# A change to a kernel

A Trainium2 kernel in raw Bass. Each change is traced through the code before it is run; then its result is given, and at the end why.

## The inputs

From the reference program:

~~~python
D_MODEL = 1024
BATCH = 1
SEQ = 128
DEPTH = 2
DEC_BATCH = 1
DEC_SEQ = 1024
PAST_LEN = 128
GRID_W = 64
CHUNK = 64
EPS = 1e-6
HEAD_DIM = 64
D_MIX = D_MODEL
HG_W = D_MIX // 4
SSD_W = D_MIX // 2
RET_W = D_MIX - HG_W - SSD_W
HG_HEADS = HG_W // HEAD_DIM
HG_DK = HEAD_DIM
HG_DV = HEAD_DIM
SSD_HEADS = SSD_W // HEAD_DIM
SSD_P = HEAD_DIM
SSD_N = 64
SSD_GROUPS = 2
SSD_CONV = 3
SSD_CONV_CH = SSD_W + 2 * SSD_GROUPS * SSD_N
RET_HEADS = RET_W // HEAD_DIM
RET_DK = HEAD_DIM
RET_DV = HEAD_DIM
RET_BWD_OFFSET = 0.5
ROPE_BASE = 10000.0
HG_COLS = 5 * HG_W
SSD_COLS = SSD_W + SSD_CONV_CH + 2 * SSD_HEADS
RET_COLS = 4 * RET_W
D_IN = HG_COLS + SSD_COLS + RET_COLS
N_EXPERTS = 16
EC_CAPACITY_FACTOR = 2
D_EXPERT = 512
kernel_name = "hybrid_diffusion_ctx_prefix_step"
_drawn_inputs = setup_inputs
def setup_inputs(seed: int = 0) -> dict:
    key = jax.random.key(seed)
    ks = iter(jax.random.split(key, 32))
    f32 = jnp.float32
    def nrm(shape, scale):
        return jax.random.normal(next(ks), shape, f32) * scale
    L, D = DEPTH, D_MODEL
    dt0 = jnp.exp(jax.random.uniform(next(ks), (L, 2, SSD_HEADS), f32, math.log(1e-3), math.log(1e-1)))
    a0 = jax.random.uniform(next(ks), (L, 2, SSD_HEADS), f32, 1.0, 16.0)
    return {
        "x_prompt": nrm((BATCH, SEQ, D), 1.0),
        "x_sample": nrm((DEC_BATCH, DEC_SEQ, D), 1.0),
        "state_hgrn": nrm((DEC_BATCH, L, 2, HG_HEADS, HG_DK, HG_DV), 0.5),
        "state_ssd": nrm((DEC_BATCH, L, 2, SSD_HEADS, SSD_N, SSD_P), 0.5),
        "state_ret": nrm((DEC_BATCH, L, 2, RET_HEADS, RET_DK, RET_DV), 0.5),
        "c": nrm((DEC_BATCH, D), 1.0),
        "c_ctx": nrm((D,), 1.0),
        "norm1_g": 1.0 + nrm((L, D), 0.02),
        "norm2_g": 1.0 + nrm((L, D), 0.02),
        "final_g": 1.0 + nrm((D,), 0.02),
        "w_ada": nrm((L, D, 6 * D), D ** -0.5),
        "b_ada": nrm((L, 6 * D), 0.02),
        "w_in": nrm((L, D, D_IN), D ** -0.5),
        "w_out": nrm((L, D_MIX, D), D_MIX ** -0.5),
        "hg_lb": nrm((L, 2, HG_W), 1.0),
        "hg_norm_g": 1.0 + nrm((L, HG_W), 0.02),
        "ssd_conv_w": nrm((L, SSD_CONV, SSD_CONV_CH), SSD_CONV ** -0.5),
        "ssd_conv_b": nrm((L, SSD_CONV_CH), 0.02),
        "ssd_dt_bias": dt0 + jnp.log(-jnp.expm1(-dt0)),
        "ssd_a_log": jnp.log(a0),
        "ssd_d": 1.0 + nrm((L, SSD_HEADS), 0.1),
        "ssd_norm_g": 1.0 + nrm((L, SSD_W), 0.02),
        "ret_norm_g": 1.0 + nrm((L, RET_W), 0.02),
        "w_router": nrm((L, D, N_EXPERTS), D ** -0.5),
        "w_gate": nrm((L, N_EXPERTS, D, D_EXPERT), D ** -0.5),
        "w_up": nrm((L, N_EXPERTS, D, D_EXPERT), D ** -0.5),
        "w_down": nrm((L, N_EXPERTS, D_EXPERT, D), D_EXPERT ** -0.5),
    }
def setup_inputs(seed=0):
    import zlib
    import numpy as np
    out = dict(_drawn_inputs(seed))
    spreads = {}
    factors = {'state_hgrn': 8.0,
     'state_ret': 2.705,
     'final_g': 7.878,
     'hg_norm_g': 13.807,
     'ssd_norm_g': 8.226,
     'ret_norm_g': 14.285,
     'norm2_g': 2.903}
    for name, (base, spread) in spreads.items():
        noise = np.random.default_rng([zlib.crc32(name.encode()), seed]).standard_normal(out[name].shape)
        drawn = base * np.exp(spread * noise) if base else spread * noise
        out[name] = jnp.asarray(drawn.astype(out[name].dtype))
    for name, factor in factors.items():
        out[name] = (out[name] * factor).astype(out[name].dtype)
    return out
~~~

## The kernel

This version passes the check below. Parts that the changes do not touch are left out, as marked.

~~~python
import math
from contextlib import ExitStack
import numpy as np
import concourse.bass as bass
from concourse import mybir
F32 = mybir.dt.float32
U8 = mybir.dt.uint8
U32 = mybir.dt.uint32
ALU = mybir.AluOpType
ACT = mybir.ActivationFunctionType
AX = mybir.AxisListType.X
P = 128
D = 1024
DC = D // P
# ... lines 15 to 18 left out
NT = T // P
# ... lines 20 to 24 left out
NE = 16
# ... lines 26 to 30 left out
A_EARLY = 2 * D
M_STEP = 2 * D // (NT - 1)
# ... lines 33 to 36 left out
C_ID, C_ONE = 0, 128
C_TRI = 256
# ... lines 39 to 45 stand in the diff
C_N = C_SIN + NT * 64
HB, RB, SB = (6, 0), (0, 2), (2, 4)
def shape_constants():
# ... lines 49 to 56 left out
    for lev in range(NL):
        half = P >> (lev + 1)
        mid = t // (2 * half) * 2 * half + half
        masks[:, lev] = (r // (2 * half) == t // (2 * half)) & ((r < mid) != (t < mid))
    for d in range(2):
        for h in range(4):
            lg = math.log1p(-(2.0 ** (-5.0 - 0.5 * d - h)))
            c[:, C_RM + h * P:C_RM + (h + 1) * P] += np.exp(lg * np.abs(t - r)) * ((r <= t) if d == 0 else (r >= t))
# ... lines 65 to 71 left out
    for tile in range(NT):
        tok = np.arange(P) + (tile - 1) * P
        ang = np.concatenate([(tok // GRID_W)[:, None] * inv, (tok % GRID_W)[:, None] * inv], 1)
        co, si = (np.cos(ang), np.sin(ang)) if tile else (np.ones_like(ang), np.zeros_like(ang))
# ... lines 76 to 82 stand in the diff
    def __init__(self, k, start=1):
        self.k, self.start = k, start
    def by(self, n, i=None):
        return n * self.k + ((i - self.k if i is not None else 0) + self.start)
    def before(self, n):
        return n * self.k + (1 - self.k)
def trunk(nc, x_prompt, x_sample, state_hgrn, state_ssd, state_ret, c, c_ctx, norm1_g, norm2_g, final_g,
# ... lines 90 to 93 left out
    with ctx:
# ... lines 95 to 104 left out
        cst = sb("cst", [P, C_N])
        lev_mask = sb("lev_mask", [P, NL, P], U8)
        ident = cst[:, C_ID:C_ID + P]
        ones = cst[:, C_ONE:C_ONE + P]
        tri = cst[:, C_TRI:C_TRI + 4 * P].rearrange("p (j t) -> p j t", j=4)
# ... lines 110 to 117 left out
        scale2 = sb("scale2", [P, NT, DC])
        shift2 = sb("shift2", [P, NT, DC])
        head_row = sb("head_row", [P, 40])
        w_r = sb("w_r", [P, DC, NE])
# ... lines 122 to 124 left out
        dtee = sb("dtee", [P, NT, 16])
        etot = sb("etot", [P, NT, 16])
# ... lines 127 to 133 stand in the diff
            def take(*shape):
                n = int(np.prod(shape))
                assert at[0] + n <= WORK, (at[0], n, WORK)
                v = work[:, at[0]:at[0] + n]
                at[0] += n
                if len(shape) > 1:
                    names = "abcd"[:len(shape)]
                    v = v.rearrange(f"p ({' '.join(names)}) -> p {' '.join(names)}", **dict(zip(names, shape)))
                return v
            return take
        bank = ctx.enter_context(nc.psum_tensor("bank", [P, 8, 512], F32))
        signals, sem = {}, {}
        def by(name, n, i=None):
            return signals[name].by(n, i)
        def before(name, n):
            return signals[name].before(n)
        W_BLOCKS = {"A": [(W_Q, 512)], "B": [(W_F, 512)], "G": [(W_G, 256), (W_DT, 16)], "U": [(W_X, 768)],
                    "V": [(W_RV, 512)], "Z": [(W_Z, 512)], "K": [(W_RQ, 512)]}
        p_w, W_SEM = {}, {}
        take = carve()
# ... lines 154 to 167 left out
        gate_row = work[:, WORK - 4 * D:WORK].rearrange("p (a b c) -> p a b c", a=2, b=2)
        take = carve(DC * (512 + 512 + 272))
# ... lines 170 to 175 left out
        take = carve(W_END + 10 * (NT + 1) * HD)
        a_slab0 = [take(DC, 512) for _ in range(4)]
        take = carve()
# ... lines 179 to 183 left out
        take = carve(W_END)
# ... lines 185 to 191 left out
        take = carve(W_END + 10 * (NT + 1) * HD)
# ... lines 193 to 198 left out
        take = carve(S_END)
# ... lines 200 to 208 left out
        take = carve(S_END)
# ... lines 210 to 233 left out
        take = carve()
# ... lines 235 to 237 left out
        take = carve(DC * (512 + 512 + 272))
# ... lines 239 to 244 left out
        take = carve(S_END)
# ... lines 246 to 249 left out
        r_x1 = take(D)
        r_xn = take(D)
# ... lines 252 to 257 stand in the diff
        LISTS = 96
        e_wg = [take(DC, DE) for _ in range(2)]
# ... lines 260 to 285 left out
        take = carve()
# ... lines 287 to 293 left out
        def arrive(eng):
            eng.drain().then_inc(phase_end, 1)
        def barrier(eng, l, ph):
            arrive(eng)
            meet(eng, l, ph)
        def meet(eng, l, ph):
            eng.wait_ge(phase_end, (l * NPH + ph) * 5)
            eng.sem_inc(tick, 1)
        class Link:
            def __init__(self, eng, name, n):
                self.eng, self.name, self.n, self.i = eng, name, n, 0
            def __call__(self, ins, last=False, steps=1):
                self.i += steps
                ins.then_inc(sem[self.name], steps)
                if last:
                    assert self.i == signals[self.name].k, (self.name, self.i)
                else:
                    self.eng.wait_ge(sem[self.name], by(self.name, self.n, self.i))
                return ins
            def hold(self, ins):
                self(ins)
# ... lines 315 to 321 stand in the diff
            "h_lv": 8, "h_lc": 8, "h_dS": 2, "h_oe": 2, "h_qe": 1, "h_st": 48,
            "z_in": 16, "u_mm": 1, "u_ev": 1, "z_mm": 3, "z_eZ": 1, "z_eK": 1, "z_eV": 1, "z_st": 32,
            "l_dt": 18, "l_bex": 1, "l_dec0": 1,
            "l_cv": 4, "l_silu": 1, "l_rope": 4, "l_rkb": 1, "l_v": 2, "l_wt": 3, "l_sum": 36, "l_row": 16, "l_ex": 3, "l_T": 2, "l_ev3": 1,
            "l_ev4": 2, "l_BC": 1, "l_ar": 1, "l_pe": 1, "l_at": 2, "l_oS": 1, "l_oeR": 1, "l_oeS": 1,
            "l_dS": 4, "l_incA": 1, "l_incD": 2, "l_qe": 1, "l_qc": 1, "l_st": 48,
# ... lines 328 to 334 stand in the diff
            "e_xta": 1, "e_gu": 4, "e_sg": 4, "e_h": 4, "e_dn": 3, "e_y": 3, "e_sc": 16, "e_scp": 64,
        }
# ... lines 337 to 352 left out
        def halves(v, level, second):
            half = P >> (level + 1)
            lead = " ".join("xyz"[:len(v.shape) - 2])
            w = v.rearrange(f"p {lead} (n two i) -> p {lead} n two i", two=2, i=half)
            return w[(slice(None),) * (len(v.shape) - 1) + (slice(None), int(second), slice(None))]
        def crossed(pair, half, part=slice(0, P), c=slice(0, 2 * P)):
            v = pair[part]
            return bass.AP(v.tensor, v.offset + c.start, [list(v.ap[0]), [2 * half, (c.stop - c.start) // (2 * half)], [2 * P + half, 2], [1, half]])
        def opposite(tot, first, half):
            m = 2 * P // half
            v = tot[:, first:, :]
            return bass.AP(v.tensor, v.offset + 1, [list(v.ap[0]), [2, m // 2], [m - 1, 2], [0, half]])
        def tile_rows(t):
            return bass.ds(t * P, P)
        MIX = (0,) + tuple(range(NT - 1, 0, -1))
# ... lines 368 to 380 left out
        def _(sp):
# ... lines 382 to 387 left out
            def load_w_in(l, tags):
                for tag in tags:
                    o = 0
                    for c0, w in W_BLOCKS[tag]:
                        sp.dma_start(p_w[tag][:, :, o:o + w], w_in[l].rearrange("(c p) n -> p c n", p=P)[:, :, c0:c0 + w]).then_inc(sem[W_SEM[tag]], 16)
# ... lines 393 to 423 left out
            def load_slab(l, t, m, i):
# ... lines 425 to 429 left out
                c0 = A_EARLY + (2 * t + i) * M_STEP
                sp.dma_start(p_slab, w_ada[l].rearrange("(p c) n -> p c n", c=DC)[:, :, c0:c0 + M_STEP]).then_inc(sem["m_in"], 16)
# ... lines 432 to 465 left out
            def load_res(l, t, n):
                sp.wait_ge(sem["r_x1"], before("r_x1", n))
                sp.sem_inc(tick, 1)
                sp.dma_start(r_x, residual_rows(l, t)).then_inc(sem["r_x_in"], 16)
            def store_sum(t, n):
                sp.wait_ge(sem["r_x1"], by("r_x1", n))
                sp.sem_inc(tick, 1)
                sp.dma_start(x_d[tile_rows(t), :], r_x1).then_inc(sem["r_xst"], 16)
            def store_normed(t, n):
                sp.wait_ge(sem["r_xn"], by("r_xn", n))
                sp.sem_inc(tick, 1)
                sp.dma_start(xn_d[tile_rows(t), :], r_xn).then_inc(sem["r_nst"], 16)
# ... lines 478 to 495 left out
            def load_vectors(l):
# ... lines 497 to 506 left out
                sp.dma_start(w_r[:, :, :], w_router[l].rearrange("(c p) e -> p c e", p=P)).then_inc(sem["a_rows_in"], 16)
# ... lines 508 to 514 left out
            sp.dma_start(cst[:, :], const_f).then_inc(const_in, 16)
# ... lines 516 to 530 left out
            for l in range(DEPTH):
# ... lines 532 to 571 left out
                barrier(sp, l, 2)
# ... lines 573 to 603 left out
                barrier(sp, l, 3)
# ... lines 605 to 611 left out
                for j in range(1, NT):
                    n = l * NT + j + 1
                    load_res(l, MIX[j], n)
                    store_sum(MIX[j - 1], n - 1)
                    if j + 3 < NT:
                        load_mix(l, j + 3)
# ... lines 618 to 627 stand in the diff
                    for i in range(4):
                        load_early(nl, i)
# ... lines 630 to 632 left out
                meet(sp, l, 5)
# ... lines 634 to 646 left out
                barrier(sp, l, 6)
# ... lines 648 to 658 left out
        def _(pe):
            def turn(out, in_, k=P):
                return pe.transpose(out, in_, cst[0:k, C_ID:C_ID + k])
            def condition_rows(i, m):
                pe.wait_ge(sem["m_in"], by("m_in", m, 16 + 16 * i))
                c0 = 256 * i
                for ch in range(DC):
                    g = ch % 4
                    mm = pe.matmul(bank[32 * g:32 * g + 32, 2, c0:c0 + M_STEP], cond_wide[:, ch, :], p_slab[:, ch, :], start=(ch < 4), stop=(ch >= 4))
# ... lines 668 to 690 left out
            def turn_rows(n):
                pe.wait_ge(sem["e_xg"], by("e_xg", n))
                for q in range(2):
                    for i in range(4):
                        mm = turn(bank[:, q, i * P:(i + 1) * P], e_x[:, (4 * q + i) * P:(4 * q + i + 1) * P])
                    mm.then_inc(sem["e_xT"], 1)
                for ch in range(DC):
                    mm = turn(bank[:, 2, ch * CAP_P:(ch + 1) * CAP_P], e_xp[0:CAP_P, ch * P:(ch + 1) * P], CAP_P)
# ... lines 699 to 712 left out
            def down(n, m, p):
                pe.wait_ge(sem[f"e_d{p}"], by(f"e_d{p}", m))
                def token_rows(bk, c0):
                    for f in range(FC):
                        pe.wait_ge(sem["e_h"], by("e_h", n, f + 1))
                        mm = pe.matmul(bank[:, bk, :], e_h[:, f, 0:CAP_S], e_wd[p][:, f, c0:c0 + 512], start=(f == 0), stop=(f == FC - 1))
                    mm.then_inc(sem["e_dn"], 1)
                token_rows(3, 0)
                for f in range(FC):
                    for g in range(4):
                        mm = pe.matmul(bank[32 * g:32 * g + CAP_P, 6, 0:Q], e_h[:, f, CAP_S:], e_wd[p][:, f, Q * g:Q * (g + 1)],
# ... lines 724 to 730 stand in the diff
                if t + 1 < NT:
                    pe.wait_ge(sem["s_b"], by("s_b", l + 1, 2 * (NT - 1 - t)))
                pe.wait_ge(sem["r_o"], before("r_o", n))
                q = r_qe2[j % 2]
                for b in range(4):
                    for h in range(2):
                        for d, st in ((0, st_f[:, t]), (1, st_b[:, t + 1])):
# ... lines 738 to 743 stand in the diff
                mm.then_inc(sem["r_i2"], 1)
            def turn_y(n):
                pe.wait_ge(sem["r_y"], by("r_y", n))
                pe.wait_ge(sem["r_yt"], before("r_yt", n))
                for half in range(2):
                    for i in range(4):
# ... lines 750 to 773 stand in the diff
            def early_columns(l):
                _, slabs, er = early_buffers(l)
                def columns(i):
                    pe.wait_ge(sem["a_er"], by("a_er", l + 1, i + 1))
                    for b in range(4):
                        mm = pe.matmul(bank[:, 7, 8 * i + 2 * b:][:, 0:2], er[:, i, b * P:(b + 1) * P], cst[:, C_PICK:C_PICK + 2], start=True, stop=True)
# ... lines 780 to 792 left out
            for l in range(DEPTH):
# ... lines 794 to 797 left out
                barrier(pe, l, 1)
# ... lines 799 to 809 left out
                for t in range(NT):
# ... lines 811 to 837 left out
                    def grams(i):
                        bk, half = 4 if i % 2 == 0 else 6, 1 << (i - 1) if i else 0
# ... lines 840 to 904 left out
                barrier(pe, l, 2)
# ... lines 906 to 917 left out
                pe.matmul(bank[:, 4, 0:144], ones, la_all[:, :, :], start=True, stop=True).then_inc(sem["l_sum"], 1)
# ... lines 919 to 922 left out
                turn(bank[0:NT * 16 - P, 5, P:2 * P], sums[:, P:NT * 16]).then_inc(sem["l_sum"], 1)
# ... lines 924 to 928 left out
                for t in range(NT):
# ... lines 930 to 963 left out
                    for i in range(4):
                        for half in range(2):
                            mm = pe.matmul(bank[rows(half), 2, i * HD:(i + 1) * HD], l_rkb[:, i * P + half * HD:][:, :HD], l_rv[:, (i % 2) * P + half * HD:][:, :HD],
# ... lines 967 to 988 left out
                barrier(pe, l, 3)
                pe.wait_ge(sem["r_w_in"], by("r_w_in", nl))
                project(l * NT + 1, 0)
                inter(l, 1)
                project(l * NT + 1, 1)
                for i in range(4):
                    pe.wait_ge(sem["a_diag"], by("a_diag", nl, i + 1))
                    if i >= 2:
                        pe.wait_ge(sem["a_rowcp"], by("a_rowcp", nl, i - 1))
                    elif i == 1:
                        pe.wait_ge(sem["r_o"], by("r_o", l * NT + 2, 2))
                    for half in range(2):
                        mm = pe.matmul(bank[:, (3, 1)[i % 2] + half, :], ones, s_diag[i][:, 4 * half:4 * half + 4, :], start=True, stop=True)
                    mm.then_inc(sem["a_rowmm"], 1)
                pe.wait_ge(sem["a_rowcp"], by("a_rowcp", nl))
                inter(l, 2)
                for j in range(1, NT):
# ... lines 1006 to 1023 stand in the diff
                    mm = turn(bank[0:LISTS, 1, i * P:(i + 1) * P], k_lg[:, i, :])
                mm.then_inc(sem["k_aT"], 1)
# ... lines 1026 to 1029 left out
                for i in range(2):
                    mm = turn(bank[:, 0, i * LISTS:(i + 1) * LISTS], k_t[:, i, :], LISTS)
                mm.then_inc(sem["k_T"], 1)
                barrier(pe, l, 5)
# ... lines 1034 to 1045 left out
                barrier(pe, l, 6)
        @block.scalar
        def _(act):
            def ev(out, in_, func=ACT.Copy, **kw):
                return act.activation(out, in_, func, **kw)
# ... lines 1051 to 1059 left out
            def early(l):
# ... lines 1061 to 1067 left out
                ev(small[:, 40:56], head_row[:, 16:32], ACT.Exp).then_inc(act_once, 1)
            def square_x(n):
# ... lines 1070 to 1072 left out
                ev(p_xn, p_x, ACT.Square, accum_out=small[:, 0:1]).then_inc(sem["p_ss"], 1)
# ... lines 1074 to 1097 left out
            def tile_h(t, n, m):
# ... lines 1099 to 1112 left out
                def pack_keys(i):
                    half = 1 << (i - 1)
# ... lines 1115 to 1118 left out
                    ev(v, crossed(h_K, half)).then_inc(sem["h_kc"], 1)
# ... lines 1120 to 1196 left out
            def modulate_a(n):
                act.wait_ge(sem["e_xT"], by("e_xT", n, 2))
                act.wait_ge(sem["e_gu"], before("e_gu", n))
                for ch in range(4, DC):
                    last = ev(e_xt[:, ch, 0:CAP_S], bank[:, 1, (ch - 4) * P:(ch - 3) * P], ACT.Identity,
                              scale=scale2[:, 1, ch:ch + 1], bias=shift2[:, 1, ch:ch + 1])
# ... lines 1203 to 1208 left out
            def squares_o(l, j):
                n = l * NT + j + 1
                act.wait_ge(sem["r_o"], by("r_o", n))
                act.wait_ge(sem["r_red"], before("r_red", n))
                ev(r_sq, r_o2[j % 2], ACT.Square).then_inc(sem["r_sq"], 1)
            def take_yT(n):
                for half in range(2):
# ... lines 1216 to 1221 stand in the diff
                ev(r_junk, r_x1, ACT.Square, accum_out=small[:, 0:1]).then_inc(sem["r_ss"], 1)
            for l in range(DEPTH):
# ... lines 1224 to 1226 left out
                barrier(act, l, 1)
# ... lines 1228 to 1234 left out
                for tag in "UV":
                    c0, w = W_BLOCKS[tag][0][0], sum(w for _, w in W_BLOCKS[tag])
                    act.dma_start(p_w[tag], w_in[l].rearrange("(c p) n -> p c n", p=P)[:, :, c0:c0 + w]).then_inc(sem[W_SEM[tag]], 16)
# ... lines 1238 to 1240 left out
                barrier(act, l, 2)
# ... lines 1242 to 1263 left out
                barrier(act, l, 3)
# ... lines 1265 to 1267 left out
                for i in range(4):
                    act.wait_ge(sem["a_rowmm"], by("a_rowmm", nl, i + 1))
                    b0 = (3, 1)[i % 2]
                    ev(gate_row[:, i // 2, i % 2, :], bank[:, b0:b0 + 2, :].rearrange("p a b -> p (a b)")).then_inc(sem["a_rowcp"], 1)
                squares_o(l, 2)
                for j in range(1, NT):
# ... lines 1274 to 1282 stand in the diff
                act.wait_ge(sem["k_aT"], by("k_aT", nl))
                ev(aff_two[0], bank[0:LISTS, 1, :]).then_inc(sem["k_at"], 1)
                if nl < DEPTH:
                    early(nl)
                barrier(act, l, 5)
# ... lines 1288 to 1293 left out
                barrier(act, l, 6)
            for t in range(NT):
# ... lines 1296 to 1301 left out
                ev(f_junk, f_x[:, t], ACT.Square, accum_out=small[:, t:t + 1]).then_inc(sem["p_ss"], 1)
        @block.vector
        def _(dve):
            def tt(out, a, b, op=ALU.mult):
                return dve.tensor_tensor(out, a, b, op)
            def bc(v, n):
                return v.unsqueeze(len(v.shape)).broadcast_to(list(v.shape) + [n])
# ... lines 1309 to 1332 left out
            def early(l):
                dve.wait_ge(sem["a_used"], by("a_used", l + 1))
                dve.wait_ge(sem["a_vecs"], by("a_vecs", l + 1, 1))
                tt(mod[:, 0:16, :], bank[:, 7, 0:32].rearrange("p (a b) -> p a b", b=2), bc(vecs[:, 16:32], 2), ALU.add).then_inc(sem["a_vecs"], 1)
                dve.wait_ge(sem["a_vecs"], by("a_vecs", l + 1))
                spread(0, 0, scale1, shift1)
            def norm_x(n):
                dve.wait_ge(sem["p_rstd"], by("p_rstd", n))
                dve.wait_ge(sem["p_xT"], before("p_xT", n))
                dve.tensor_scalar(p_xn, p_x, small[:, 2:3], None, ALU.mult).then_inc(sem["p_xn"], 1)
# ... lines 1343 to 1367 left out
            def tile_h(t, n, m):
# ... lines 1369 to 1386 left out
                for i in range(8):
# ... lines 1388 to 1390 left out
                    if i:
                        half = 1 << (i - 1)
                        if i == 1:
                            dve.wait_ge(sem["h_kc"], by("h_kc", n, 1))
                        for pair, first in ((h_K, 1), (h_Q, 0)):
                            v = crossed(pair, half)
                            tt(v, v, opposite(h_tot[i - 1], first, half)).then_inc(sem["h_x"], 1)
# ... lines 1398 to 1437 left out
            def exponents(t, n):
# ... lines 1439 to 1441 left out
                tt(l_ex, l_row[:, 0], bc(l_sum[:, t, 0:8], P), ALU.subtract).then_inc(sem["l_ex"], 1)
                tt(l_row[:, 1], l_row[:, 1], bc(l_sum[:, t, 8:16], P), ALU.subtract).then_inc(sem["l_ex"], 1)
# ... lines 1444 to 1491 left out
            def modulate_d(n):
# ... lines 1493 to 1501 left out
                tt(e_xt[:, :, CAP_S:], e_xt[:, :, CAP_S:], bc(shift2[:, 0, :], CAP_P), ALU.add).then_inc(sem["e_xtd"], 1)
# ... lines 1503 to 1507 left out
            def weighted(e, n):
# ... lines 1509 to 1515 left out
                dve.scalar_tensor_tensor(out=e_y[:, 0:512], in0=bank[:, 3, :], scalar=e_g[:, 0:1],
                                         in1=gate_row[:, 1, 1, 0:512], op0=ALU.mult, op1=ALU.mult).then_inc(sem["e_y"], 1)
                dve.wait_ge(sem["e_dn"], by("e_dn", n, 2))
                dve.scalar_tensor_tensor(out=e_yp[:, 0:Q], in0=bank[:, 6, 0:Q], scalar=e_g[:, 1:2],
                                         in1=e_gq, op0=ALU.mult, op1=ALU.mult).then_inc(sem["e_y"], 1)
                dve.wait_ge(sem["e_dn"], by("e_dn", n))
                dve.scalar_tensor_tensor(out=e_y[:, 512:D], in0=bank[:, 7, :], scalar=e_g[:, 0:1],
                                         in1=gate_row[:, 1, 1, 512:D], op0=ALU.mult, op1=ALU.mult).then_inc(sem["e_y"], 1)
# ... lines 1524 to 1531 left out
            def diagonal(i, nl):
                k0 = 16 if i < 2 else 40
                tt(s_diag[i], ident.unsqueeze(1).broadcast_to([P, DC, P]), bc(mod[:, k0:k0 + 8, i % 2], P)).then_inc(sem["a_diag"], 1)
            def mix_states(l, j):
                t, n, m = MIX[j], l * NT + j + 1, l * (NT - 1) + j
                r_o = r_o2[j % 2]
# ... lines 1538 to 1549 left out
                o_s = r_o[:, 256:768]
                ln(tt(o_s, o_s, r_t1, ALU.add))
                ln(tt(o_s, o_s, r_t2, ALU.add))
            def mix_gate(l, j):
                n, r_o = l * NT + j + 1, r_o2[j % 2]
                name, k = set_of(l, j)
                dve.wait_ge(sem[name], k)
                ln = Link(dve, "r_o", n)
                ln.i = 4 if j else 0
                o_s, o_r = r_o[:, 256:768], r_o[:, 768:1024].rearrange("p (a b) -> p a b", b=HD)
                ln(tt(o_s, o_s, r_g2[j % 2][:, 0:512]), steps=1 if j else 5)
                ln(dve.tensor_reduce(small[:, 4:8], o_r, AX, ALU.add))
                ln(dve.tensor_scalar(small[:, 4:8], small[:, 4:8], -1.0 / HD, None, ALU.mult))
                ln(tt(o_r, o_r, bc(small[:, 4:8], HD), ALU.add), last=True)
            def sums(n):
                dve.wait_ge(sem["r_sq"], by("r_sq", n))
                dve.wait_ge(sem["r_var"], before("r_var", n))
                dve.tensor_reduce(small[:, 32:48], r_sq.rearrange("p (a b) -> p a b", b=HD), AX, ALU.add).then_inc(sem["r_red"], 1)
                dve.wait_ge(sem["r_red"], by("r_red", n, 1))
                dve.tensor_reduce(small[:, 8:9], small[:, 36:44], AX, ALU.add).then_inc(sem["r_red"], 1)
            def normed(l, j):
                n, r_o = l * NT + j + 1, r_o2[j % 2]
# ... lines 1572 to 1574 left out
                tt(v, r_o.rearrange("p (a b) -> p a b", b=HD), bc(small[:, 48:64], HD)).then_inc(sem["r_y"], 1)
# ... lines 1576 to 1578 left out
            def gated(kind, n):
                dve.wait_ge(sem["r_x1"], before("r_x1", n))
                for half in range(2):
                    dve.wait_ge(sem["r_out"], by("r_out", n, half + 1))
                    tt(r_gy[:, half * 512:(half + 1) * 512], bank[:, 5 + half, :],
                       gate_row[:, 0, kind, half * 512:(half + 1) * 512]).then_inc(sem["r_gy"], 1)
                dve.wait_ge(sem["r_gy"], by("r_gy", n))
                dve.wait_ge(sem["r_x_in"], by("r_x_in", n))
                dve.wait_ge(sem["r_xst"], before("r_xst", n))
                dve.wait_ge(sem["r_ss"], before("r_ss", n))
# ... lines 1589 to 1608 stand in the diff
                    early(0)
                barrier(dve, l, 1)
# ... lines 1611 to 1621 left out
                barrier(dve, l, 2)
# ... lines 1623 to 1625 left out
                ln = Link(dve, "l_dt", nl)
                ln(tt(dt_all[:, :, :], dt_all[:, :, :], bias, ALU.add))
                ln(dve.scalar_tensor_tensor(out=flat[1], in0=dts, scalar=-1.0, in1=dts, op0=ALU.mult, op1=ALU.min))
# ... lines 1629 to 1634 left out
                ln(dve.tensor_scalar(flat[2], flat[3], 1.0 / 17, None, ALU.mult))
                for odd in (15, 13, 11, 9, 7, 5, 3):
                    ln(dve.scalar_tensor_tensor(out=flat[2], in0=flat[2], scalar=1.0 / odd, in1=flat[3], op0=ALU.add, op1=ALU.mult))
                ln(dve.scalar_tensor_tensor(out=flat[2], in0=flat[2], scalar=1.0, in1=flat[0], op0=ALU.add, op1=ALU.mult))
                ln(dve.tensor_scalar(dts, dts, 0.0, None, ALU.max))
                ln(dve.scalar_tensor_tensor(out=dts, in0=flat[2], scalar=2.0, in1=dts, op0=ALU.mult, op1=ALU.add))
                ln(dve.scalar_tensor_tensor(out=la_all[:, :, :], in0=dt_all[:, :, :], scalar=-1.0,
                                            in1=small[:, 40:56].unsqueeze(1).broadcast_to([P, NT, 16]), op0=ALU.mult, op1=ALU.mult), last=True)
# ... lines 1643 to 1645 left out
                for d in range(2):
                    for g in range(2):
                        dve.tensor_copy(dec[rows(g), :, d, SB[d]:SB[d] + 4], etot[rows(g), :, 8 * d + 4 * g:8 * d + 4 * g + 4])
                    last = dve.tensor_copy(dec[:, :, d, RB[d]:RB[d] + 2], cst[:, C_RT + 2 * d:C_RT + 2 * d + 2].unsqueeze(1).broadcast_to([P, NT, 2]))
# ... lines 1650 to 1654 left out
                barrier(dve, l, 3)
                for i in range(4):
                    diagonal(i, nl)
                spread(24, 8, scale2, shift2)
# ... lines 1659 to 1662 left out
                dve.wait_ge(sem["a_rowmm"], by("a_rowmm", nl, 1))
                dve.wait_ge(sem["a_rowcp"], by("a_rowcp", nl, 1))
                gated(0, l * NT + 1)
# ... lines 1666 to 1690 stand in the diff
                ln(dve.memset(k_lg, -1.0))
                ln(dve.tensor_reduce(k_red, lg_all[:, :, :], AX, ALU.max))
                ln(tt(lg_all[:, :, :], lg_all[:, :, :], bc(k_red, NE), ALU.subtract), last=True)
                dve.wait_ge(sem["k_e"], by("k_e", nl))
                ln = Link(dve, "k_soft", nl)
                ln(dve.tensor_reduce(k_red, lg_all[:, :, :], AX, ALU.add))
                ln(dve.reciprocal(k_red, k_red))
                ln(tt(k_lg.rearrange("p i (s x) -> p s i x", s=3)[:, 0:2, :, 0:NE], lg_all[:, 1:NT, :].rearrange("p (s i) x -> p s i x", s=2),
                      bc(k_red[:, 1:NT].rearrange("p (s i) -> p s i", s=2), NE)))
                ln(tt(k_lg[:, 0, 64:64 + NE], lg_all[:, 0, :], k_red[:, 0:1].broadcast_to([P, NE])), last=True)
                dve.wait_ge(sem["k_at"], by("k_at", nl))
                dve.sem_inc(tick, 1)
                ln = Link(dve, "k_r", nl)
# ... lines 1704 to 1742 left out
                barrier(dve, l, 5)
# ... lines 1744 to 1751 left out
                barrier(dve, l, 6)
# ... lines 1753 to 1760 left out
        def _(pool):
            def tt(out, a, b, op=ALU.mult):
                return pool.tensor_tensor(out, a, b, op)
            def bc(v, n):
                return v.unsqueeze(len(v.shape)).broadcast_to(list(v.shape) + [n])
# ... lines 1766 to 1773 left out
            def rstd(src, mid, out, ss, rv, rs, used, n):
# ... lines 1775 to 1777 left out
                pool.tensor_scalar(small[:, mid:mid + 1], small[:, src:src + 1], 1.0 / D, EPS, ALU.mult, ALU.add).then_inc(sem[rv], 1)
# ... lines 1779 to 1781 left out
                tt(small[:, out:out + 1], small[:, mid:mid + 1], minus_half[:, 0:1], ALU.pow).then_inc(sem[rs], 1)
# ... lines 1783 to 1790 left out
            def step_back(l, t):
# ... lines 1792 to 1795 left out
                tt(r_step, st_b[:, t + 2], bc(dec[:, t + 1, 1, :], HD)).then_inc(sem["s_b"], 1)
# ... lines 1797 to 1799 left out
            def step_on(l, t):
# ... lines 1801 to 1810 left out
                tt(temp, st_f[:, t], bc(dec[:, t, 0, :], HD)).then_inc(sem["s_f"], 1)
# ... lines 1812 to 1814 left out
            def variances(n):
# ... lines 1816 to 1824 left out
                tt(small[:, 48:64], small[:, 32:48], minus_half[:, :], ALU.pow).then_inc(sem["r_rs"], 1)
            def residual(n):
                rstd(0, 1, 2, "r_ss", "r_rv2", "r_rs2", "r_xn", n)
            for l in range(DEPTH):
                nl = l + 1
                barrier(pool, l, 1)
                with pool.Fori(0, NT) as t:
                    rstd(0, 1, 2, "p_ss", "p_rv", "p_rstd", "p_xn", l * NT + t + 1)
                barrier(pool, l, 2)
# ... lines 1834 to 1870 left out
                def weighted_values(t, n):
# ... lines 1872 to 1886 left out
                    tt(l_sk.rearrange("p (a b) -> p a b", b=HD), xs, bc(head_row[:, 32:40], HD)).then_inc(sem["l_v"], 1)
# ... lines 1888 to 1908 left out
                barrier(pool, l, 3)
# ... lines 1910 to 1925 left out
                barrier(pool, l, 4)
                for g in range(4):
                    pool.tensor_copy(e_gq[32 * g:32 * g + 32, :], gate_row[32 * g:32 * g + 32, 1, 0, Q * g:Q * (g + 1)])
                arrive(pool)
# ... lines 1930 to 1941 left out
                def scatter(e, n):
# ... lines 1943 to 1960 left out
                    pool.indirect_dma_start(x_d, bass.IndirectOffsetOnAxis(ap=k_j[:, 0:1].bitcast(U32), axis=0), e_y, None, compute_op=ALU.add)\
                        .then_inc(sem["e_sc"], 16)
# ... lines 1963 to 1968 stand in the diff
                pool.wait_ge(sem["e_xg"], by("e_xg", l * NE + 1))
                pool.sem_inc(tick, 1)
# ... lines 1971 to 1981 left out
                meet(pool, l, 6)
            for g in range(NT // 3):
                n = DEPTH * NT + g + 1
                ss, rv, rs = (small[:, o + 3 * g:o + 3 * g + 3] for o in (0, 16, 32))
                pool.wait_ge(sem["p_ss"], by("p_ss", DEPTH * NT + 3 * g + 3))
                pool.sem_inc(tick, 1)
                pool.tensor_scalar(rv, ss, 1.0 / D, EPS, ALU.mult, ALU.add).then_inc(sem["p_rv"], 1)
# ... lines 1989 to 2012 left out
~~~

## The check

Each version is built for the chip and then run in the instruction-level simulator with its race detector on. The run must end, and the outputs must be finite and agree with the reference within bounds. A version can fail by a data race, a semaphore race, a deadlock, NaN or inf, wrong values, a read of memory that it has not written, or a refusal by the build. The simulator fills memory that was never written with NaN and refuses most reads of bytes that still belong to an earlier tile. The race detector takes semaphore waits and drains, with what follows from them, as order. Queue order serves between TensorE's matmuls and transposes, except in the row-tile case below; on another engine it does not order a compute instruction's write after an earlier compute instruction's read, whatever the distance. It also counts as data races, when nothing orders them, two engines on one PSUM bank and 32-partition quadrant, reads included; two matmuls from different row tiles of one tiling mode into one bank and quadrant; and two Pool instructions in which different Q7 cores both read or both write the same 16 partitions, the cores being counted from each operand's start partition. A wait on an engine's compute instruction covers its earlier compute instructions. Most reads of SBUF or PSUM bytes last written under another tensor's name are refused, padding included.

## Change 1, to the kernel above

~~~diff
--- before.py
+++ after.py
@@ -39,7 +39,7 @@
 C_RK = C_TRI + 4 * P
 C_RT = C_RK + 8
 C_PICK = C_RT + 4
-C_RM = C_PICK + 2
+C_RM = C_PICK + NE
 C_RQ = C_RM + 4 * P
 C_COS = C_RQ + 4 * P
 C_SIN = C_COS + NT * 64
@@ -76,7 +76,7 @@
         for j, sc in enumerate((1.0, HD ** -0.5)):
             c[:, C_COS + tile * 64 + j * 32:][:, :32] = co * sc
             c[:, C_SIN + tile * 64 + j * 32:][:, :32] = si * sc
-    for j in range(2):
+    for j in range(NE):
         c[:, C_PICK + j] = i % 32 == j
     return c.astype(np.float32), masks.reshape(P, NL * P)
 class Signal:
@@ -127,7 +127,7 @@
         dec = sb("dec", [P, NT, 2, 8])
         small = sb("small", [P, 64])
         lg_all = sb("lg_all", [P, NT, NE])
-        WORK = 48024
+        WORK = 48008
         work = sb("work", [P, WORK])
         def carve(start=0):
             at = [start]
@@ -252,6 +252,11 @@
         r_ht = take(DC, P)
         r_junk = take(D)
         r_step = take(8, HD)
+        r_wr = take(2, DC, 32)
+        r_wb = take(2, DC, NE)
+        r_bt = take(2, NE)
+        r_bias = take(2, NE)
+        r_l4 = take(P)
         s_diag = [v.rearrange("p (a b) -> p a b", b=P) for v in (r_gy, r_xn, r_junk)] + [r_ht]
         Q = D // 4
         take = carve(DC * (512 + 512 + 272))
@@ -315,7 +320,7 @@
                 self.eng.sem_inc(tick, 1)
         COUNTS = {
             "a_rows_in": 144, "gain_in": 48, "a_slab0_in": 16, "a_slab1_in": 16, "a_slab2_in": 16, "a_slab3_in": 16, "a_used": 5, "a_er": 4, "m_in": 32, "m_used": 2, "m_row": 2, "a_vecT": 1, "a_vecs": 2,
-            "a_diag": 4, "a_rowmm": 4, "a_rowcp": 4,
+            "a_diag": 9, "a_rowmm": 5, "a_rowcp": 4,
             "p_x_in": 16, "p_ss": 1, "p_rv": 1, "p_rstd": 1, "p_xn": 1, "p_xT": 1, "p_hTd": 1, "p_hTa": 1, "p_hst": 16,
             "p_mm": 3, "p_eA": 1, "p_q": 1, "p_eB": 1, "p_f": 3, "p_sg": 1, "p_eG": 1, "p_gst": 16,
             "h_T": 3, "h_ev1": 3 , "h_qk": 2, "h_tt": 8, "h_x": 14, "h_kc": 7, "h_kb": 2,
@@ -328,7 +333,7 @@
             "s_in": 128, "s_f": 14, "s_b": 14, "s_out": 128, "r_w_in": 16,
             "r_in0": 48, "r_in1": 48, "r_x_in": 16, "r_gg": 1, "r_i1": 1, "r_i2": 1, "r_o": 8, "r_sq": 1,
             "r_red": 2, "r_var": 1, "r_rs": 1, "r_y": 2, "r_yT": 2, "r_yt": 2, "r_out": 2, "r_gy": 2, "r_x1": 1,
-            "r_ss": 1, "r_rv2": 1, "r_rs2": 1, "r_xn": 1, "r_xT": 2, "r_ht": 1, "r_lg": 1, "r_lgc": 1,
+            "r_ss": 1, "r_rv2": 1, "r_rs2": 1, "r_xn": 1, "r_xT": 2, "r_htd": 1, "r_hta": 2, "r_lg": 2, "r_lgc": 1,
             "r_xst": 16, "r_nst": 16,
             "k_mx": 3, "k_e": 1, "k_soft": 4, "k_aT": 1, "k_at": 1, "k_r": 3 * (CAP_S // 8) + 5, "k_done": 2, "k_T": 1,
             "e_w0": 32, "e_w1": 32, "e_d0": 16, "e_d1": 16, "e_ic": 1, "e_jc": 1, "e_gc": 1, "e_xg": 32, "e_xT": 3, "e_xtd": 2,
@@ -618,10 +623,11 @@
                     store_normed(MIX[j - 1], n - 1)
                 store_sum(MIX[NT - 1], l * NT + NT)
                 store_normed(MIX[NT - 1], l * NT + NT)
+                arrive(sp)
                 for name, k in (("r_xst", l * NT + NT), ("r_nst", l * NT + NT), ("s_out", nl)):
                     sp.wait_ge(sem[name], by(name, k))
                     sp.sem_inc(tick, 1)
-                barrier(sp, l, 4)
+                meet(sp, l, 4)
                 arrive(sp)
                 if nl < DEPTH:
                     load_vectors(nl)
@@ -724,7 +730,7 @@
                                        start=(f == 0), stop=(f == FC - 1))
                 mm.then_inc(sem["e_dn"], 1)
                 token_rows(7, 512)
-            def inter(l, j):
+            def inter(l, j, shared=None):
                 t, n, m = MIX[j], l * NT + j + 1, l * (NT - 1) + j
                 name, k = set_of(l, j)
                 pe.wait_ge(sem[name], k)
@@ -738,6 +744,8 @@
                             mm = pe.matmul(bank[:, 7 * h, b * HD:(b + 1) * HD], q[rows(h), d * 4 + b, :], st[rows(h), (HB[d] if b < 2 else RB[d] - 2) + b, :],
                                            start=(d == 0), stop=(d == 1))
                 mm.then_inc(sem["r_i1"], 1)
+                if shared is not None:
+                    pe.wait_ge(sem["r_lgc"], by("r_lgc", shared))
                 for d, st in ((0, st_f[:, t]), (1, st_b[:, t + 1])):
                     for g in range(2):
                         mm = pe.matmul(bank[:, 1 + g, d * 256:(d + 1) * 256], q[rows(g), 8, :], st[rows(g), SB[d]:SB[d] + 4, :], start=True, stop=True)
@@ -750,24 +758,31 @@
                         ch = half * 4 + i
                         mm = turn(bank[:, 3 + half, i * P:(i + 1) * P], r_y[:, ch * P:(ch + 1) * P])
                     mm.then_inc(sem["r_yT"], 1)
-            def project(n, half):
+            def project(n, half, c0=0, c1=DC):
                 pe.wait_ge(sem["r_yt"], by("r_yt", n))
                 pe.wait_ge(sem["r_gy"], before("r_gy", n))
-                for ch in range(DC):
+                for ch in range(c0, c1):
                     mm = pe.matmul(bank[:, 5 + half, :], r_yt[:, ch, :], r_w[:, ch, half * 512:(half + 1) * 512], start=(ch == 0), stop=(ch == DC - 1))
-                mm.then_inc(sem["r_out"], 1)
-            def turn_xn(n):
-                pe.wait_ge(sem["r_xn"], by("r_xn", n))
+                if c1 == DC:
+                    mm.then_inc(sem["r_out"], 1)
+            def turn_sum(n):
+                pe.wait_ge(sem["r_x1"], by("r_x1", n))
                 for half in range(2):
                     for i in range(4):
                         ch = half * 4 + i
-                        mm = turn(bank[:, 7 * half, i * P:(i + 1) * P], r_xn[:, ch * P:(ch + 1) * P])
+                        mm = turn(bank[:, 7 * half, i * P:(i + 1) * P], r_x1[:, ch * P:(ch + 1) * P])
                     mm.then_inc(sem["r_xT"], 1)
-            def router(n):
-                pe.wait_ge(sem["r_ht"], by("r_ht", n))
+            def router(n, cd):
+                pe.wait_ge(sem["r_htd"], by("r_htd", n))
+                pe.wait_ge(sem["r_hta"], by("r_hta", n, 1))
                 for ch in range(DC):
-                    mm = pe.matmul(bank[:, 1, 0:NE], r_ht[:, ch, :], w_r[:, ch, :], start=(ch == 0), stop=(ch == DC - 1))
+                    g = ch % 4
+                    mm = pe.matmul(bank[32 * g:32 * g + 32, 3, 0:P], r_wr[:, cd, ch, :], r_ht[:, ch, :], start=(ch < 4), stop=(ch >= 4))
                 mm.then_inc(sem["r_lg"], 1)
+            def pick(n):
+                pe.wait_ge(sem["r_hta"], by("r_hta", n))
+                pe.wait_ge(sem["r_lgc"], before("r_lgc", n))
+                pe.matmul(bank[:, 1, 0:NE], r_l4, cst[:, C_PICK:C_PICK + NE], start=True, stop=True).then_inc(sem["r_lg"], 1)
             def early_vectors(l):
                 pe.wait_ge(sem["a_rows_in"], by("a_rows_in", l + 1))
                 turn(bank[:, 6, 0:88], early_buffers(l)[0][0:88, :], 88).then_inc(sem["a_vecT"], 1)
@@ -1006,18 +1021,23 @@
                     n = l * NT + j + 1
                     turn_y(n)
                     if j + 2 < NT:
-                        if j >= 2:
-                            pe.wait_ge(sem["r_lgc"], by("r_lgc", n - 2))
-                        inter(l, j + 2)
+                        inter(l, j + 2, n - 2 if j >= 2 else None)
                     project(n, 0)
-                    turn_xn(n - 1)
-                    project(n, 1)
-                    if j >= 2:
-                        pe.wait_ge(sem["r_lgc"], by("r_lgc", n - 2))
-                    router(n - 1)
-                turn_xn(l * NT + NT)
-                pe.wait_ge(sem["r_lgc"], by("r_lgc", l * NT + NT - 1))
-                router(l * NT + NT)
+                    if j == 1:
+                        pe.wait_ge(sem["a_diag"], by("a_diag", nl, 8))
+                        pe.matmul(bank[:, 4, 0:2 * NE], ones, r_bt, start=True, stop=True).then_inc(sem["a_rowmm"], 1)
+                    if j + 2 < NT:
+                        pe.wait_ge(sem["r_o"], by("r_o", n + 2, 2))
+                    turn_sum(n - 1)
+                    project(n, 1, 0, 4)
+                    router(n - 1, int(j > 1))
+                    project(n, 1, 4)
+                    if j == 1:
+                        pe.wait_ge(sem["a_diag"], by("a_diag", nl))
+                    pick(n - 1)
+                turn_sum(l * NT + NT)
+                router(l * NT + NT, 1)
+                pick(l * NT + NT)
                 barrier(pe, l, 4)
                 pe.wait_ge(sem["k_soft"], by("k_soft", nl))
                 for i in range(4):
@@ -1216,6 +1236,13 @@
                     act.wait_ge(sem["r_yT"], by("r_yT", n, half + 1))
                     act.wait_ge(sem["r_out"], before("r_out", n))
                     ev(r_yt[:, 4 * half:4 * half + 4, :], bank[:, 3 + half, :].rearrange("p (a b) -> p a b", a=4)).then_inc(sem["r_yt"], 1)
+            def take_sum(n):
+                act.wait_ge(sem["r_xT"], by("r_xT", n, 2))
+                act.wait_ge(sem["r_lg"], before("r_lg", n) - 1)
+                ev(r_ht[:, 4:8, :], bank[:, 7, :].rearrange("p (a b) -> p a b", a=4)).then_inc(sem["r_hta"], 1)
+            def take_logits(n):
+                act.wait_ge(sem["r_lg"], by("r_lg", n, 1))
+                ev(r_l4, bank[:, 3, 0:P]).then_inc(sem["r_hta"], 1)
             def squares_x(n):
                 act.wait_ge(sem["r_x1"], by("r_x1", n))
                 act.wait_ge(sem["r_rv2"], before("r_rv2", n))
@@ -1274,9 +1301,13 @@
                     n = l * NT + j + 1
                     take_yT(n)
                     squares_x(n - 1)
+                    take_sum(n - 1)
                     if j + 2 < NT:
                         squares_o(l, j + 2)
+                    take_logits(n - 1)
                 squares_x(l * NT + NT)
+                take_sum(l * NT + NT)
+                take_logits(l * NT + NT)
                 barrier(act, l, 4)
                 act.wait_ge(sem["k_mx"], by("k_mx", nl))
                 ev(lg_all[:, :, :], lg_all[:, :, :], ACT.Exp).then_inc(sem["k_e"], 1)
@@ -1589,20 +1620,27 @@
                 tt(r_x1, r_x, r_gy, ALU.add).then_inc(sem["r_x1"], 1)
             def second_norm(n):
                 dve.wait_ge(sem["r_rs2"], by("r_rs2", n))
-                dve.wait_ge(sem["r_xT"], before("r_xT", n))
                 dve.wait_ge(sem["r_nst"], before("r_nst", n))
                 dve.tensor_scalar(r_xn, r_x1, small[:, 2:3], None, ALU.mult).then_inc(sem["r_xn"], 1)
-            def modulated(t, n):
-                for ch in range(DC):
-                    if ch % 4 == 0:
-                        dve.wait_ge(sem["r_xT"], by("r_xT", n, ch // 4 + 1))
-                        dve.wait_ge(sem["r_lg"], before("r_lg", n))
-                    last = dve.tensor_scalar(r_ht[:, ch, :], bank[:, 7 * (ch // 4), (ch % 4) * P:(ch % 4 + 1) * P],
-                                             scale2[:, t, ch:ch + 1], shift2[:, t, ch:ch + 1], ALU.mult, ALU.add)
-                last.then_inc(sem["r_ht"], 1)
+            def take_sum(n):
+                dve.wait_ge(sem["r_xT"], by("r_xT", n, 1))
+                dve.wait_ge(sem["r_lg"], before("r_lg", n) - 1)
+                dve.tensor_copy(r_ht[:, 0:4, :], bank[:, 0, :].rearrange("p (a b) -> p a b", a=4)).then_inc(sem["r_htd"], 1)
             def logits(t, n):
                 dve.wait_ge(sem["r_lg"], by("r_lg", n))
-                dve.tensor_copy(lg_all[:, t, :], bank[:, 1, 0:NE]).then_inc(sem["r_lgc"], 1)
+                dve.wait_ge(sem["r_rs2"], by("r_rs2", n))
+                dve.scalar_tensor_tensor(out=lg_all[:, t, :], in0=bank[:, 1, 0:NE], scalar=small[:, 2:3], in1=r_bias[:, int(t > 0), :],
+                                         op0=ALU.mult, op1=ALU.add).then_inc(sem["r_lgc"], 1)
+            def router_weights(nl):
+                ln = Link(dve, "a_diag", nl)
+                ln.i = 4
+                ln(dve.memset(r_wr, 0.0))
+                for cd in range(2):
+                    tt(r_wb[:, cd], w_r[:, :, :], bc(shift2[:, cd, :], NE))
+                    last = tt(r_wr[:, cd, :, 0:NE], w_r[:, :, :], bc(scale2[:, cd, :], NE))
+                ln(last)
+                for cd in range(2):
+                    ln(dve.tensor_reduce(r_bt[:, cd, :], r_wb[:, cd].rearrange("p c e -> p e c"), AX, ALU.add))
             for l in range(DEPTH):
                 nl = l + 1
                 if l == 0:
@@ -1666,25 +1704,30 @@
                 mix_states(l, 2)
                 mix_gate(l, 2)
                 sums(l * NT + 3)
+                router_weights(nl)
                 dve.wait_ge(sem["a_rowcp"], by("a_rowcp", nl))
                 for j in range(1, NT):
                     n = l * NT + j + 1
                     if j >= 2:
+                        logits(MIX[j - 2], n - 2)
                         gated(1, n - 1)
                     if j + 1 < NT:
                         normed(l, j + 1)
                     if j + 2 < NT:
                         mix_states(l, j + 2)
+                    if j == 1:
+                        dve.wait_ge(sem["a_rowmm"], by("a_rowmm", nl))
+                        dve.tensor_copy(r_bias, bank[:, 4, 0:2 * NE].rearrange("p (a b) -> p a b", a=2)).then_inc(sem["a_diag"], 1)
                     second_norm(n - 1)
                     if j + 2 < NT:
                         mix_gate(l, j + 2)
-                    modulated(MIX[j - 1], n - 1)
+                    take_sum(n - 1)
                     if j + 2 < NT:
                         sums(n + 2)
-                    logits(MIX[j - 1], n - 1)
+                logits(MIX[NT - 2], l * NT + NT - 1)
                 gated(1, l * NT + NT)
+                take_sum(l * NT + NT)
                 second_norm(l * NT + NT)
-                modulated(MIX[NT - 1], l * NT + NT)
                 logits(MIX[NT - 1], l * NT + NT)
                 barrier(dve, l, 4)
                 ln = Link(dve, "k_mx", nl)
@@ -1963,6 +2006,8 @@
                     quarter(2)
                     quarter(3)
                 pool.wait_ge(sem["k_r"], by("k_r", nl))
+                for name in ("r_xst", "r_nst"):
+                    pool.wait_ge(sem[name], by(name, l * NT + NT))
                 pool.sem_inc(tick, 1)
                 gather(0, l * NE + 1)
                 meet(pool, l, 5)
~~~

### Trace

1. Hunks in order.
- `C_RM = C_PICK + NE` and the pick loop over `NE`: `cst` grows by 14 columns, `WORK` drops by 16 to 48008.
- New carves `r_wr`, `r_wb`, `r_bt`, `r_bias`, `r_l4`: 512+256+32+32+128 = 960 words after `r_step`.
- Counts: `a_diag` 9, `a_rowmm` 5, `r_ht` becomes `r_htd` 1 and `r_hta` 2, `r_lg` 2.
- SP: `arrive` for phase 4 moves ahead of the waits on `r_xst`, `r_nst`, `s_out`.
- PE `inter`: optional `r_lgc` wait before banks 1, 2.
- PE: `project` split by chunk; `turn_sum` reads `r_x1` into banks 0, 7; `router` writes bank 3 in four column tiles; `pick` writes bank 1; a bias matmul writes bank 4.
- ACT: `take_sum` (bank 7 to `r_ht[:, 4:8]`), `take_logits` (bank 3 to `r_l4`).
- DVE: `second_norm` loses the `r_xT` wait; `take_sum`, new `logits`, `router_weights`, copy of bank 4 to `r_bias`.
- Pool: waits on `r_xst`, `r_nst` before the first `gather`.

2. Constants. `NT = 9`, from `ones @ la_all` being 144 = NT·16 columns wide. `by(n, i) = n·k + i − k + start`. With `nl` and `n` starting at 1, `by(1, 1)` equals 1 + start, and `Link` waits on `by(n, 1)` after one increment; `tick` and the semaphore set-up are left out, so values below are written as "i-th increment of trip n". `before(n)` equals `by(n−1)` for start 1. `before("r_lg", n) − 1` is then the first increment of trip n−1, the router matmuls, which are the readers of `r_ht`. That orders both `take_sum` writes after the previous router.

3. Do unchanged waits on the changed counts still mean the same? PE has `pe.wait_ge(sem["a_diag"], by("a_diag", nl, i + 1))` and ACT `by("a_rowmm", nl, i + 1)`: indexed, unaffected. DVE waits `by("a_rowmm", nl, 1)`: indexed. Increments of `a_diag`: 4 diagonals, memset (5), `ln(last)` (6), two reduces (7, 8), the `r_bias` copy (9). Total 9. `a_rowmm`: 4 rows plus the bias matmul, 5. Lines 1659 to 1662 and 1666 to 1670 are partly left out; a wait there without an index cannot be checked.

4. Space. The sum of the tensor sizes changes by +14 −16 words, so that sum shrinks. The `assert at[0] + n <= WORK` and the distance of the new 960 words from `gate_row` at `WORK − 4·D` = 43912 depend on `S_END` and takes that are left out; the sum cannot be formed.

5. Who orders the overwrite of `r_x1` after its new reader? `turn_sum(n)` on PE reads `r_x1`; `gated(n+1)` on DVE writes it, waiting on `r_x1`, `r_out`, `r_gy`, `r_x_in`, `r_xst`, `r_ss`. PE trip j issues `turn_sum(n−1)` between `project(n, 0)` and `project(n, 1, 4)`. `gated(n)` waits `by("r_out", n, 2)`, incremented on the last matmul of `project(n, 1, 4)`, which covers the earlier transposes. Closed.

6. `r_xn` without the `r_xT` wait. PE no longer reads it except as `s_diag[1]`. `second_norm` first runs after `dve.wait_ge(sem["a_rowcp"], by("a_rowcp", nl))`, which follows all four row matmuls. The same line covers `r_ht` as `s_diag[3]` on DVE. ACT `take_sum` waits on `r_xT`, a later PE increment.

7. Banks 0 and 7. `turn_sum(n−1)` overwrites what `inter(l, j+2)` left for `mix_states`. It waits `by("r_o", n + 2, 2)` when j+2 < 9. The printed tail of `mix_states` has two links on `o_s`, so the first two of four come earlier; PE already uses `by("r_o", l*NT+2, 2)` to free banks 1, 2. The bank reads themselves are left out. For j = 7, 8 no `inter` runs. The last one (j = 6, `inter(l, 8)`) was waited for in trip 6. Earlier the order came through `r_xn` after `mix_states`. Next direction: `inter(l, j+3)` rewrites banks 0, 7 after `router(n−1)` waited on `r_htd` and the first `r_hta`, so both copies are finished.

8. Bank 3. `turn_y(n)` writes, `take_yT(n)` reads, `project(n, ·)` waits `r_yt` in full, then `router(n−1)` writes. `take_logits` reads after `by("r_lg", n, 1)`; `pick` waits `by("r_hta", n)`, so `turn_y(n+1)` follows that read. Accumulation: `start=(ch < 4)` clears bank 3 on quadrant g only. The Trainium skill, "PSUM — Partial Sum Buffer", makes the zero region bank × written quadrant, so the four groups are independent. All use K = 128, one row tile. `r_wr` columns 16 to 31 are zero by the memset, so all of `r_l4` is written.

9. `r_l4` overwrite: `take_logits(n)` follows `router(n)`, which PE issues after `pick(n−1)`; the wait covers it.

10. Bank 4 at j = 1. Bias matmul follows `project(n, 0)`, which waited for `take_yT` to finish. DVE copies it after `a_rowmm` 5. PE waits `a_diag` 9 before `pick`, so `turn_y` of trip 2 follows the copy. `r_bias` is read in `logits` after `r_lg`, which follows that PE wait. `r_wr` is covered by the wait for 8.

11. Bank 1. `pick(n−1)` writes it after `inter(l, j+2)` wrote it for `mix_states`. `turn_sum` waited only for link 2 of `r_o`, but `router(n−1)` waited `r_htd`, the DVE `take_sum` issued after `mix_states`, which covers every read. `logits(n−2)` in DVE trip j reads; `inter(l, j+2, n−2)` waits on `r_lgc` before writing banks 1, 2; `pick` waits `before("r_lgc")`.

12. `small[:, 2:3]` gains a later reader. `logits(n−2)` reads the rstd of tile n−2; Pool `residual(n−1)` overwrites it. That needs `r_ss(n−1)`, from `squares_x(n−1)`, which waits `r_x1(n−1)`, incremented in `gated(1, n−1)`, issued on DVE after `logits(n−2)`. The wait covers the earlier read, and the value is still tile n−2's. The tail has `logits(NT−2)` before the last `gated`. Closed.

13. `router_weights` on DVE. The memset is waited for. `ln(last)` covers `r_wb` before the reduces. `scale2`, `shift2` come from `spread`, covered by the `a_diag` 5 wait on DVE itself. Layer 1 rewrites come after barriers. `cd` 1 stands for tiles 1 to 8, as `scale2[:, 1]` does in `modulate_a`. Arithmetic: rstd·(x·(scale·w)) + shift·w equals the old form; `ones @ r_bt` sums partitions.

14. Deadlock, trip 2. DVE `logits(n−2)` needs `pick` from PE trip 1. PE `turn_y(n)` needs `normed` from DVE trip 1. `inter` needs `r_o(n+1)` (trip 1) and `r_lgc(n−2)`. `mix_states` needs `inter`; `turn_sum` needs `gated` and link 2. DVE `second_norm` needs ACT `squares_x`, after `take_yT`. ACT `take_sum`, then `squares_o` needing `mix_gate`, which precedes DVE `take_sum`. `router`, `take_logits`, `pick` follow. No cycle. Trip 1: the `r_bias` copy needs only `project(n, 0)`.

15. Early `arrive(sp)`. Other engines may pass phase 4 with stores of `r_x1`, `r_xn` and states in flight. SP's second `arrive` stays after the waits and `meet`, so the count of 5 per phase is unambiguous and phase 5 work is covered. `gather` waits on both stores. Where the `k_` buffers of phase 4 are carved is left out.

16. Forecast. No printed line shows a fault. The riskiest printed access is the deferred read of `small[:, 2:3]`, closed through the `r_x1` wait in `squares_x`; the early arrival is the open risk on unprinted carves. A pass is expected.

Verdict before the run: it passes the check (chance of passing: 66 in 100).

### Result

The version passed the check.

## Why change 1 passed

A near version failed with a data race:

~~~text
PsumBankConflict: PSUM bank conflict (core 0): DVE READ(bank) and the earlier PE WRITE(bank) both use PSUM bank 7, partitions 0-31, and nothing orders them: the earlier instruction is PE instruction #2134 and engine DVE is only synchronized with PE instructions through #2121.
Prior Instruction I-4199 :  PE Matmult wait:S[a_diag]>=9 out=[dt.float32@bank_set+3840:[[4096, 128], [1, 32]]] in=[dt.float32@work_set+39296:[[48008, 128], [1, 32]], dt.float32@cst_set+128:[[2972, 128], [1, 128]]] start_tensor_calc=True stop_tensor_calc=True tile_size=(128, 128) tile_position=(0, 0)  update:S[a_rowmm]++1
[cut]
~~~

From that version to this one (the hunks that bear on the fault; 6 others are left out):

~~~diff
--- before.py
+++ after.py
@@ -1019,18 +1022,18 @@
                     turn_y(n)
                     if j + 2 < NT:
-                        inter(l, j + 2)
-                    if j >= 2:
-                        pick(n - 2)
+                        inter(l, j + 2, n - 2 if j >= 2 else None)
                     project(n, 0)
                     if j == 1:
                         pe.wait_ge(sem["a_diag"], by("a_diag", nl, 8))
-                        pe.matmul(bank[:, 7, 2 * P:2 * P + 2 * NE], ones, r_bt, start=True, stop=True).then_inc(sem["a_rowmm"], 1)
-                        pe.wait_ge(sem["a_diag"], by("a_diag", nl))
+                        pe.matmul(bank[:, 4, 0:2 * NE], ones, r_bt, start=True, stop=True).then_inc(sem["a_rowmm"], 1)
                     if j + 2 < NT:
                         pe.wait_ge(sem["r_o"], by("r_o", n + 2, 2))
                     turn_sum(n - 1)
-                    project(n, 1)
+                    project(n, 1, 0, 4)
                     router(n - 1, int(j > 1))
-                pick(l * NT + NT - 1)
+                    project(n, 1, 4)
+                    if j == 1:
+                        pe.wait_ge(sem["a_diag"], by("a_diag", nl))
+                    pick(n - 1)
                 turn_sum(l * NT + NT)
                 router(l * NT + NT, 1)
@@ -1715,5 +1718,5 @@
                     if j == 1:
                         dve.wait_ge(sem["a_rowmm"], by("a_rowmm", nl))
-                        dve.tensor_copy(r_bias, bank[:, 7, 2 * P:2 * P + 2 * NE].rearrange("p (a b) -> p a b", a=2)).then_inc(sem["a_diag"], 1)
+                        dve.tensor_copy(r_bias, bank[:, 4, 0:2 * NE].rearrange("p (a b) -> p a b", a=2)).then_inc(sem["a_diag"], 1)
                     second_norm(n - 1)
                     if j + 2 < NT:
~~~

The tight spot is the PSUM bank chosen for the bias matmul at `j == 1`. The Trainium skill, "PSUM — Partial Sum Buffer", states the rule: two engines on one bank and quadrant collide even at disjoint columns.

The near version wrote `bank[:, 7, 2 * P:2 * P + 2 * NE]`. The message's offset 3840 is 7·512 + 256, just past columns 0 to 255, which `inter` fills. That matmul waited only on `a_diag` and stood ahead of `pe.wait_ge(sem["r_o"], by("r_o", n + 2, 2))`, the line that protects `turn_sum`'s writes to bank 7.

The printed message does not name the DVE reader. It is likely `mix_states(l, 3)`, whose reads are left out. The count fits: from #2121 to #2134 is 13, which is the 4 `r_i2` matmuls, the 8 of `project(n, 0)` and the bias matmul. DVE then knew PE only through `r_i1`.

The passing version writes `bank[:, 4, 0:2 * NE]`. Its earlier reader, `take_yT(n)`, is finished, because `project(n, 0)` waits on `by("r_yt", n)`. DVE copies after `by("a_rowmm", nl)`, and `pe.wait_ge(sem["a_diag"], by("a_diag", nl))` before `pick` holds the next `turn_y` behind that copy. Behaviour on a chip: not run.

The trace in hindsight. Step 10 decided it by closing bank 4 on both sides; step 16 ranked `small[:, 2:3]` above it.

Step 3, "1666 to 1670 are partly left out", is false: those lines are printed in the diff, and their one wait is on `a_rowcp`, whose count stays 4. Step 14, "needs only `project(n, 0)`", is false: the bias matmul also waits on `by("a_diag", nl, 8)`, raised by `router_weights` before the loop.

Steps 7 and 12 rested on left-out lines (the bank reads in `mix_states`, the waits in `rstd`), steps 4 and 15 on unprinted carves. The pass settles these for the simulator: the 960 words fit and the early `arrive(sp)` raised no race.

To carry over. When a new matmul output is placed in spare columns of a PSUM bank, list every ScalarE and VectorE access to that bank and quadrant around it, and find a semaphore wait on each side. Disjoint columns give no protection.
